# A change to a kernel

A Trainium2 kernel in Tile. Each change is traced through the code before it is run; then its result is given, and at the end why.

## The inputs

From the reference program:

~~~python
D_MODEL = 1024
BATCH = 1
SEQ = 256
DEPTH = 2
GRID_W = 64
CTX_LEN = 256
EPS = 1e-6
HA = 4
DKA = 128
DVA = 128
CONV_K = 3
CHUNK_A = 64
HB = 4
DKB = 64
DVB = 128
GATE_RANK = 16
GATE_NORM = 16.0
CHUNK_B = 16
HC = 4
DKC = 64
DVC = 128
Q_BLOCK = 128
ROPE_THETA = 10000.0
D_FF = 2816
N_EXPERTS = 8
TOP_K = 2
N_DENSE = (DEPTH + 1) // 2
N_MOE = DEPTH // 2
CONV_CH = 2 * HA * DKA + HA * DVA
IN_SIZES = (HA * DKA, HA * DKA, HA * DVA, HA * DVA, 2 * HA, 2 * HA,
            HB * DKB, HB * DKB, HB * DVB, HB * DVB, 2 * GATE_RANK,
            2 * HC * DKC, 2 * HC * DKC, HC * DVC,
            3 * D_MODEL)
IN_COLS = sum(IN_SIZES)
kernel_name = 'hybrid_deltanet_gla_diffattn_moe_dit'
_drawn_inputs = setup_inputs
def setup_inputs(seed: int = 0) -> dict:
    key = jax.random.key(seed)
    ks = iter(jax.random.split(key, 40))
    f32 = jnp.float32
    def nrm(shape, scale):
        return jax.random.normal(next(ks), shape, f32) * scale
    def gain(shape):
        return 1.0 + nrm(shape, 0.02)
    dt = jnp.exp(jax.random.uniform(next(ks), (DEPTH, 2, HA), f32, math.log(1e-3), math.log(1e-1)))
    return {
        'x': nrm((BATCH, SEQ, D_MODEL), 1.0),
        'c': nrm((BATCH, D_MODEL), 1.0),
        'ctx': nrm((BATCH, CTX_LEN, D_MODEL), 1.0),
        'c_ctx': nrm((D_MODEL,), 1.0),
        'w_mod': nrm((DEPTH, D_MODEL, 6 * D_MODEL), 0.5 * D_MODEL ** -0.5),
        'b_mod': nrm((DEPTH, 6 * D_MODEL), 0.01),
        'norm1_g': gain((DEPTH, D_MODEL)),
        'norm2_g': gain((DEPTH, D_MODEL)),
        'w_in': nrm((DEPTH, D_MODEL, IN_COLS), D_MODEL ** -0.5),
        'conv_a': nrm((DEPTH, CONV_K, CONV_CH), CONV_K ** -0.5),
        'a_log': jnp.log(jax.random.uniform(next(ks), (DEPTH, 2, HA), f32, 1.0, 16.0)),
        'dt_bias': dt + jnp.log(-jnp.expm1(-dt)),
        'gn_a': gain((DEPTH, DVA)),
        'w_gate2': nrm((DEPTH, 2, GATE_RANK, HB * DKB), GATE_RANK ** -0.5),
        'b_gate': nrm((DEPTH, 2, HB * DKB), 0.1),
        'gn_b': gain((DEPTH, DVB)),
        'lam_c': nrm((DEPTH, 4, DKC), 0.1),
        'gn_c': gain((DEPTH, DVC)),
        'w_o_a': nrm((DEPTH, HA * DVA, D_MODEL), (HA * DVA) ** -0.5),
        'w_o_b': nrm((DEPTH, HB * DVB, D_MODEL), (HB * DVB) ** -0.5),
        'w_o_c': nrm((DEPTH, HC * DVC, D_MODEL), (HC * DVC) ** -0.5),
        'w_out': nrm((DEPTH, D_MODEL, D_MODEL), D_MODEL ** -0.5),
        'ffn_w1': nrm((N_DENSE, D_MODEL, D_FF), D_MODEL ** -0.5),
        'ffn_w3': nrm((N_DENSE, D_MODEL, D_FF), D_MODEL ** -0.5),
        'ffn_w2': nrm((N_DENSE, D_FF, D_MODEL), D_FF ** -0.5),
        'router_w': nrm((N_MOE, D_MODEL, N_EXPERTS), D_MODEL ** -0.5),
        'moe_w1': nrm((N_MOE, N_EXPERTS, D_MODEL, D_FF), D_MODEL ** -0.5),
        'moe_w3': nrm((N_MOE, N_EXPERTS, D_MODEL, D_FF), D_MODEL ** -0.5),
        'moe_w2': nrm((N_MOE, N_EXPERTS, D_FF, D_MODEL), D_FF ** -0.5),
        'final_g': gain((D_MODEL,)),
    }
def setup_inputs(seed=0):
    import zlib
    import numpy as np
    out = dict(_drawn_inputs(seed))
    spreads = {}
    factors = {'norm1_g': 4.164,
     'norm2_g': 8.078,
     'gn_a': 6.517,
     'b_gate': 3.369,
     'gn_b': 5.965,
     'gn_c': 47.56,
     'final_g': 8.472}
    for name, (base, spread) in spreads.items():
        noise = np.random.default_rng([zlib.crc32(name.encode()), seed]).standard_normal(out[name].shape)
        drawn = base * np.exp(spread * noise) if base else spread * noise
        out[name] = __import__('jax').numpy.asarray(drawn.astype(out[name].dtype))
    for name, factor in factors.items():
        out[name] = (out[name] * factor).astype(out[name].dtype)
    return out
~~~

## The kernel

This version passes the check below. Parts that the changes do not touch are left out, as marked.

~~~python
import math
from contextlib import ExitStack
import numpy as np
import concourse.bass as bass
import concourse.tile as tile
from concourse import mybir
F32 = mybir.dt.float32
F32R = mybir.dt.float32r
U8 = mybir.dt.uint8
I32 = mybir.dt.int32
AF = mybir.ActivationFunctionType
OP = mybir.AluOpType
AX = mybir.AxisListType
DM = 1024
NT = 512
EPS = 1e-6
LEVELS = (64, 32, 16, 8, 4, 2, 1)
N_RAW = 3
N_CH, N_SM, N_SD, N_HL = 13, 8, 6, 3
MOE_RAW = (1, 0, 0)
MOE_PART = 3
MOE_PRE, MOE_AT = 6, 0
def _fm(a, k):
    return a.reshape(k, 128, a.shape[-1]).transpose(1, 0, 2)
def _rows(v):
    return np.broadcast_to(v.reshape(1, -1), (128, v.size))
PAR = {}
def _par_cols():
    o = 0
    sizes = [("cc", 16), ("fin", 8), ("rout", 64)]
    for l in range(2):
        sizes += [(f"bmod{l}", 48), (f"n1{l}", 8), (f"n2{l}", 8), (f"conv{l}", 36), (f"gna{l}", 1),
                  (f"gnb{l}", 1), (f"gnc{l}", 1), (f"alog{l}", 8), (f"dtb{l}", 8), (f"lam{l}", 4)]
    for n, s in sizes:
        PAR[n] = (o, o + s)
        o += s
    return o
PAR_W = _par_cols()
CST = {}
for _i, (_n, _s) in enumerate([("ident", 128), ("tri0", 128), ("tri1", 128), ("neg0", 128),
                               ("neg1", 128), ("perm", 128), ("iota", 128), ("cos", 256), ("sin", 256), ("e8", 8), ("sum4", 2)]):
    _o = max([v[1] for v in CST.values()], default=0)
    CST[_n] = (_o, _o + _s)
CST_W = max(v[1] for v in CST.values())
def _constants():
    t = np.arange(128)[:, None]
    x = np.arange(128)[None, :]
    c = np.zeros((128, CST_W), np.float32)
    def put(n, v):
        a, b = CST[n]
        c[:v.shape[0], a:b] = v
    put("ident", (t == x).astype(np.float32))
    put("tri0", (t <= x).astype(np.float32))
    put("tri1", (t >= x).astype(np.float32))
    put("neg0", np.where(t <= x, 0.0, -1000.0))
    put("neg1", np.where(t >= x, 0.0, -1000.0))
    put("sum4", (t % 32 == np.arange(2)[None, :]).astype(np.float32))
    put("iota", np.broadcast_to(x, (128, 128)).astype(np.float32))
    put("e8", np.broadcast_to(8.0 - np.arange(8), (128, 8)).astype(np.float32))
    perm = np.zeros((128, 128), np.float32)
    for m in range(128):
        if m % 32 < 16:
            perm[m + 16, m] = -1.0
        else:
            perm[m - 16, m] = 1.0
    put("perm", perm)
    tok = np.arange(256)
    inv = (np.float32(10000.0) ** (-np.arange(16, dtype=np.float32) / np.float32(16))).astype(np.float32)
    row = (tok // 64).astype(np.float32)
    col = (tok % 64).astype(np.float32)
    ang = np.zeros((128, 256), np.float32)
    for p in range(128):
        ang[p] = (row if p % 64 < 32 else col) * inv[p % 16]
    put("cos", np.cos(ang))
    put("sin", np.sin(ang))
# ... lines 76 to 94 left out
UNITS = ([(0, i) for i in range(2)] + [(512, i) for i in range(2)] + [(1024, i) for i in range(2)]
# ... lines 96 to 98 left out
U_QA, U_KA, U_VA, U_ZA, U_QB, U_KB, U_RB, U_QC, U_KC, U_VB, U_VC, U_G = 0, 2, 4, 6, 8, 9, 10, 12, 14, 16, 18, 20
# ... lines 100 to 105 left out
    def put(n, v):
        p, q = PAR[n]
        par[:, p:q] = v.reshape(128, q - p)
# ... lines 109 to 159 left out
class Prog:
    def __init__(self, tc, I, out, es, dbg=None, stop=None):
        self.tc, self.nc, self.I, self.out, self.dbg, self.stop = tc, tc.nc, I, out, dbg, stop
        self.cp = es.enter_context(tc.tile_pool(name="cst", bufs=1))
        self.st = es.enter_context(tc.tile_pool(name="stream", bufs=1))
        self.wk = es.enter_context(tc.tile_pool(name="work", bufs=1))
        self.pp = es.enter_context(tc.tile_pool(name="psum", bufs=1, space=bass.MemoryType.PSUM))
    def ch(self, shape, name, dt=F32):
        return self.wk.tile([128] + shape, dt, name=name, tag="c", bufs=N_CH)
    def sm(self, shape, name, dt=F32):
        return self.wk.tile([128] + shape, dt, name=name, tag="s", bufs=N_SM)
    def sd(self, shape, name, dt=F32):
        return self.wk.tile([128] + shape, dt, name=name, tag="d", bufs=N_SD)
    def ti(self, shape, name, dt=F32):
        return self.wk.tile([128] + shape, dt, name=name, tag="t", bufs=9)
    def pm(self, shape=(512,), name="pm"):
        return self.pp.tile([128] + list(shape), F32, name=name, tag="mm", bufs=3)
    def pq(self, shape=(512,), name="pq"):
        return self.pp.tile([128] + list(shape), F32, name=name, tag="q", bufs=5)
    def con(self, shape, name, dt=F32):
        return self.cp.tile(shape, dt, name=name, bufs=1)
    def dump(self, name, ap):
        if self.dbg is not None and name in self.dbg:
            self.nc.sync.dma_start(self.dbg[name], ap)
    def load(self, src, shape, tag="raw"):
        n = shape[0]
        if tag == "raw":
            r = self.st.tile([128] + shape, F32, name="raw", tag="raw", bufs=N_RAW)
        else:
            r = self.ch(shape, "rawc")
        self.nc.sync.dma_start(r, src.rearrange("p (a b) -> p a b", a=n))
        return r
    def part(self, v):
        nc = self.nc
        h = self.st.tile(list(v.shape), F32R, name="whi", tag="hi", bufs=N_HL)
        l = self.st.tile(list(v.shape), F32R, name="wlo", tag="lo", bufs=N_HL)
        nc.scalar.copy(h, v)
        nc.vector.tensor_sub(l, v, h.bitcast(F32))
        return h, l
    def split(self, hi, lo, src, n_src=None):
        self.nc.scalar.copy(hi, src)
        self.nc.vector.tensor_sub(lo, src, hi.bitcast(F32))
    def mm3(self, p, wh, wl, ah, al, first, last):
        mm = self.nc.tensor.matmul
        mm(p, wh, ah, start=first, stop=False)
        mm(p, wh, al, start=False, stop=False)
        mm(p, wl, ah, start=False, stop=last)
    def setup(self):
        nc, I = self.nc, self.I
        par = self.con([128, PAR_W], "par")
        nc.sync.dma_start(par[:, :PAR["bmod1"][0]], I["par"][:, :PAR["bmod1"][0]])
        self.P = lambda n: par[:, PAR[n][0]:PAR[n][1]]
# ... lines 212 to 230 left out
    def setup2(self):
        nc, I = self.nc, self.I
        nc.sync.dma_start(self.par[:, PAR["bmod1"][0]:], I["par"][:, PAR["bmod1"][0]:])
        mk = self.con([128, 900], "mk", U8)
        r = self.st.tile([128, 900], F32, name="raw", tag="raw", bufs=N_RAW)
# ... lines 236 to 240 left out
        for d in range(2):
            r = self.st.tile([128, 1152], F32, name="raw", tag="raw", bufs=N_RAW)
            nc.sync.dma_start(r, I["wl"][:, d])
            nc.scalar.copy(wl[:, d], r)
        self.wl = wl
        self.rt = self.con([128, 2, 8, 8], "rt", F32R)
# ... lines 247 to 264 left out
    def mod_unit(self, l, u, tag="raw"):
        nc = self.nc
        w = self.load(self.I["wmod"][l, u], [8, 256], tag)
        p = self.pm()
        for k in range(8):
            j = 32 * (k % 4)
            nc.tensor.matmul(p[j:j + 32, :256], self.cs[:, 2 * k:2 * k + 32], w[:, k], start=k < 4, stop=k >= 4)
        r = self.sd([256], "modr")
        nc.scalar.copy(r, p[:, :256])
        return l, u, r
    def mod_put(self, l, u, r):
        nc = self.nc
        q = self.pm()
        for a in range(2):
            nc.tensor.matmul(q[:, 2 * a:2 * a + 2], r[:, a * 128:(a + 1) * 128], self.C("sum4"), start=True, stop=True)
        b = self.P(f"bmod{l}")[:, 2 * u:2 * u + 2]
        nc.vector.tensor_add(self.mod[l][:, 2 * u:2 * u + 2, :], q[:, :4].rearrange("p (a b) -> p a b", a=2),
                             b[:, :, None].to_broadcast([128, 2, 2]))
    def mods(self, units, tag="raw"):
        prev = None
        for l, u in units:
            cur = self.mod_unit(l, u, tag)
            if prev:
                self.mod_put(*prev)
            prev = cur
            yield
        self.mod_put(*prev)
    def mod_a(self, l, i, k0=0, k1=8):
        nc = self.nc
        if (l, i) not in self.A:
            self.A[l, i] = self.con([128, 8, 2], f"A{l}{i}")
        s = (1 if i == 1 else 4) * 8
        n = k1 - k0
        nc.vector.scalar_tensor_tensor(self.A[l, i][:, k0:k1], self.mod[l][:, s + k0:s + k1], 1.0,
                                       self.P(f"n{i}{l}")[:, k0:k1, None].to_broadcast([128, n, 2]),
                                       op0=OP.add, op1=OP.mult)
    def exp_tables(self):
        self.tc.keep_in_program_order(self.nc.scalar.preload_act_table_set("natural_log_exp_and_others"))
    def sigmoid(self, dst, x):
        nc = self.nc
        nc.scalar.activation(dst, x, AF.Exp, scale=-1.0)
        nc.scalar.activation(dst, dst, AF.Ln, bias=self.one)
        nc.scalar.activation(dst, dst, AF.Exp, scale=-1.0)
    def rstd(self, ps, n, scale, bias=None):
        nc = self.nc
        t = self.sd([512], "rs")
        nc.scalar.activation(t[:, :n], ps, AF.Ln, bias=self.eps, scale=scale)
        nc.scalar.activation(t[:, :n], t[:, :n], AF.Exp, bias=self.zero if bias is None else bias, scale=-0.5)
        return t
    def norm_stats(self, x):
        nc = self.nc
        p = self.pq()
        for k in range(0, 8, 2):
            sq = self.sd([2, 256], "sq")
            nc.scalar.activation(sq, x[:, k:k + 2], AF.Square)
            for a in range(2):
                nc.tensor.matmul(p[:, :256], self.ones, sq[:, a], start=k + a == 0, stop=k + a == 7)
        return self.rstd(p[:, :256], 256, 1.0 / DM)
    def norm_only(self, xs):
        r = self.norm_stats(xs)
        for k in range(0, 8, 2):
            self.nc.vector.tensor_mul(xs[:, k:k + 2], xs[:, k:k + 2], r[:, None, :256].to_broadcast([128, 2, 256]))
    def norm_mod(self, l, i, x, c0, normed=False):
        nc = self.nc
        A = self.A[l, i]
        s = 0 if i == 1 else 24
        B = self.mod[l][:, s:s + 8]
        n = 512 - c0
        per = 2048 // n
        HH, HL = [], []
        for H, nm in ((HH, "hh"), (HL, "hl")):
# ... lines 336 to 340 left out
        for k in range(8):
            for (a, m, xs), r in zip(halves, rs):
# ... lines 343 to 348 left out
                nc.scalar.activation(HH[k][:, v], t[:, :256], AF.Identity, bias=B[:, k, m:m + 1],
                                     scale=A[:, k, m:m + 1])
                nc.vector.tensor_scalar(t[:, :256], t[:, :256], A[:, k, m:m + 1], B[:, k, m:m + 1],
                                        op0=OP.mult, op1=OP.add)
                nc.vector.tensor_sub(HL[k][:, v], t[:, :256], HH[k][:, v].bitcast(F32))
        return HH, HL
    def proj(self, l, u, H, c0=0, c1=512):
        hh, hl = H
        w = self.load(self.I["win"][l, u], [8, 256])
        for c in range(2):
            wh, wl = self.part(w[:, :, c * 128:(c + 1) * 128])
            p = self.pm()
            for k in range(8):
                self.mm3(p[:, :c1 - c0], wh[:, k], wl[:, k], hh[k][:, c0:c1], hl[k][:, c0:c1], k == 0, k == 7)
            yield p[:, :c1 - c0]
        next(self.todo, None)
    def proj_tok(self, l, u, H, dst):
        nc = self.nc
        hh, hl = H
        for c in range(2):
            w = self.load(self.I["win"][l, u + c], [8, 256])
            ws = [self.part(w[:, 4 * j:4 * j + 4]) for j in range(2)]
            for t in range(4):
                p = self.pm()
                s = slice(t * 128, (t + 1) * 128)
                for k in range(8):
                    wh, wl = ws[k // 4]
                    self.mm3(p[:, :256], hh[k][:, s], hl[k][:, s], wh[:, k % 4], wl[:, k % 4], k == 0, k == 7)
                nc.scalar.copy(dst[:, t, c * 256:(c + 1) * 256], p[:, :256])
            next(self.todo, None)
    def a_proj(self, l, H):
        nc = self.nc
        conv = self.P(f"conv{l}").rearrange("p (c k) -> p c k", k=3)
        T = {}
        for n, u0, c0 in (("k", U_KA, 0), ("v", U_VA, 0), ("q", U_QA, 256 * l)):
            nt = 512 - c0
            T[n] = self.ch([4, nt], n + "T")
            ct = {"q": 0, "k": 4, "v": 8}[n]
            for u in range(2):
                for c, p in enumerate(self.proj(l, u0 + u, H, c0)):
                    h = 2 * u + c
                    w = conv[:, ct + h]
                    acc = self.sm([512], "cv")
                    nc.scalar.activation(acc[:, :nt], p, AF.Copy, scale=w[:, 1:2])
                    av = acc[:, :nt].rearrange("p (s t) -> p s t", t=256)
                    pv = p.rearrange("p (s t) -> p s t", t=256)
                    nc.vector.scalar_tensor_tensor(av[:, :, 1:], pv[:, :, :255], w[:, 0:1], av[:, :, 1:],
                                                   op0=OP.mult, op1=OP.add)
                    nc.vector.scalar_tensor_tensor(av[:, :, :255], pv[:, :, 1:], w[:, 2:3], av[:, :, :255],
                                                   op0=OP.mult, op1=OP.add)
                    d = T[n][:, h]
                    self.sigmoid(d, acc[:, :nt])
                    nc.vector.tensor_mul(d, d, acc[:, :nt])
                    if n != "v":
                        sq = self.sd([512], "sq")
                        nc.scalar.activation(sq[:, :nt], d, AF.Square)
                        ps = self.pq()
                        nc.tensor.matmul(ps[:, :nt], self.ones, sq[:, :nt], start=True, stop=True)
                        rs = self.rstd(ps[:, :nt], nt, 1.0, self.lnq if n == "q" else None)
                        nc.vector.tensor_mul(d, d, rs[:, :nt])
        self.T = T
    def small_proj(self, l, H):
# ... lines 411 to 416 left out
        smt = self.con([48, 512], "smt")
        nc.scalar.copy(smt, p[:48])
        self.glr = smt
        q = self.pq((4, 48))
        for t in range(4):
            nc.tensor.transpose(q[:, t], smt[:, t * 128:(t + 1) * 128], self.C("ident")[:48, :48])
        X = self.sm([4, 16], "X")
# ... lines 424 to 427 left out
        nc.scalar.activation(ab, X, AF.Abs)
        nc.scalar.activation(ab, ab, AF.Exp, scale=-1.0)
        nc.scalar.activation(ab, ab, AF.Ln, bias=self.one)
        nc.vector.scalar_tensor_tensor(X, X, 0.0, ab, op0=OP.max, op1=OP.add)
# ... lines 432 to 436 left out
        D = {n: self.con([128, 2, 4, 4], n) for n in ("beta", "gc", "negc", "bk", "egl")}
        nc.scalar.activation(D["beta"], X[:, :, 0:8].rearrange("p t (d h) -> p d t h", d=2), AF.Exp, scale=-1.0)
        gd = g.rearrange("p t (d h) -> p d t h", d=2)
        c = self.pq((2, 2, 4, 4))
# ... lines 441 to 451 left out
    def a_rows(self, d, tt):
        R = self.pq((4, 128), "R")
        for h in range(4):
            self.nc.tensor.transpose(R[:, h], self.D["gc"][:, d, tt, h:h + 1].to_broadcast([128, 128]),
                                     self.C("ident"))
        return R
    def a_decay(self, d, tt, R):
        nc = self.nc
        E = self.sm([4, 128], "E")
        for h in range(4):
            nc.vector.scalar_tensor_tensor(E[:, h], R[:, h], self.D["gc"][:, d, tt, h:h + 1], self.C(f"neg{d}"),
                                           op0=OP.subtract, op1=OP.min)
        nc.scalar.activation(E, E, AF.Exp)
        return E
    def a_prep(self, l):
        nc, T, D = self.nc, self.T, self.D
        s = {"U": [self.ch([16, 128], f"U{d}") for d in range(2)], "v": self.ch([4, 4, 128], "vtok")}
        for tt in range(4):
            cs = slice(tt * 128, (tt + 1) * 128)
            p = self.pq((4, 128), "tp")
            for h in range(4):
                nc.tensor.transpose(p[:, h], T["v"][:, h, cs], self.C("ident"))
            nc.scalar.copy(s["v"][:, tt], p)
        for tt in range(4):
            cs = slice(tt * 128, (tt + 1) * 128)
            G = self.pq((4, 128), "G")
            for h in range(4):
                nc.tensor.matmul(G[:, h], T["k"][:, h, cs], T["k"][:, h, cs], start=True, stop=True)
            for d in range(2):
                E = self.a_decay(d, tt, self.a_rows(d, tt))
                for h in range(4):
                    nc.vector.scalar_tensor_tensor(s["U"][d][:, 4 * tt + h], G[:, h], D["beta"][:, d, tt, h:h + 1],
                                                   E[:, h], op0=OP.mult, op1=OP.mult)
        return s
    def a_inv(self, s):
        nc = self.nc
        U = s["U"]
        W1 = self.ch([2, 32, 32], "W1")
        W2 = self.ch([2, 32, 32], "W2")
        Dg, M, N, Y = W1[:, 0], W1[:, 1], W2[:, 0], W2[:, 1]
        nc.gpsimd.memset(Y, 0.0)
        nc.gpsimd.memset(Y.rearrange("p i j -> p (i j)")[:, 0:1024:33], 1.0)
        quad = [slice(b * 32, (b + 1) * 32) for b in range(4)]
        for d in range(2):
            for b, r in enumerate(quad):
# ... lines 497 to 499 left out
                else:
                    nc.scalar.copy(dst, src)
        nc.vector.transpose(M, Dg)
        dmb = self.dmask[:, :, None].to_broadcast([128, 32, 32])
        nc.scalar.copy(N, M)
        nc.vector.copy_predicated(N, dmb, M.rearrange("p i j -> p j i"))
        for c in range(31):
# ... lines 507 to 512 left out
        Z, Ps, Qs = M, Dg, N
        nc.scalar.copy(Z, Y)
        nc.vector.copy_predicated(Z, dmb, Y.rearrange("p i j -> p j i"))
        nc.vector.transpose(Ps, Z)
        nc.vector.transpose(Qs, Z.rearrange("p i j -> p j i"))
        for d in range(2):
            for b, r in enumerate(quad):
                dst, src = U[d][r, :, r], Ps[r, :, 16 * d:16 * d + 16].rearrange("p i m -> p m i")
                if b % 2:
                    nc.vector.tensor_copy(dst, src)
                else:
                    nc.scalar.copy(dst, src)
        Q = W1.rearrange("p a i j -> p (a i j)").rearrange("p (d m j) -> p d m j", d=2, m=16)
        nc.gpsimd.memset(Q, 0.0)
        for d in range(2):
            for b, r in enumerate(quad):
                c = slice((b % 2) * 32, (b % 2) * 32 + 32)
                dst, src = Q[r, d, :, c], Qs[r, :, 16 * d:16 * d + 16].rearrange("p i m -> p m i")
                if b % 2:
                    nc.vector.tensor_copy(dst, src)
                else:
                    nc.scalar.copy(dst, src)
        mm = nc.tensor.matmul
        for size in (32, 64):
            nm = 512 // size
            for m0 in range(0, 16, nm):
                for d in range(2):
                    ms = range(m0, m0 + nm)
                    mv = slice(m0, m0 + nm)
                    v = self.pq((nm, size), "v")
                    x = self.pq((nm, size), "x")
                    V = self.sm([nm, size], "V")
                    rng = []
                    for pr in range(64 // size):
                        r0 = pr * 2 * size
                        lo, hi = slice(r0, r0 + size), slice(r0 + size, r0 + 2 * size)
                        J, K = (lo, hi) if d == 0 else (hi, lo)
                        rng.append((J, K, slice(J.start % 64, J.start % 64 + size)))
                    for J, K, qj in rng:
                        for n, m in enumerate(ms):
                            mm(v[K, n], U[d][J, m, K], Q[J, d, m, qj], start=True, stop=True)
                        nc.scalar.copy(V[K], v[K])
                    for J, K, qj in rng:
                        for n, m in enumerate(ms):
                            mm(x[J, n], V[K, n], U[d][K, m, K], start=True, stop=True)
                        nc.vector.tensor_scalar(U[d][J, mv, K], x[J], -1.0, None, op0=OP.mult)
                    if size == 32:
                        J, K, qj = rng[d]
                        y = self.pq((nm, size), "y")
                        for n, m in enumerate(ms):
                            mm(y[K, n], U[d][K, m, K], V[K, n], start=True, stop=True)
                        nc.scalar.activation(Q[K, d, mv, qj], y[K], AF.Copy, scale=-1.0)
    def a_scan(self, l, s):
        nc, D, T = self.nc, self.D, self.T
        t0 = 2 * l
        ktok = self.ch([4, 4, 128], "ktok")
        oT = self.ch([4, 512 - 256 * l], "oTa")
        mm = nc.tensor.matmul
        bc = lambda n, d, tt: D[n][:, d, tt][:, :, None].to_broadcast([128, 4, 128])
        S = [None, None]
        wT = {}
        for tt in (0, 1, 3, 2):
            p = self.pq((4, 128), "tp")
            for h in range(4):
                nc.tensor.transpose(p[:, h], T["k"][:, h, tt * 128:(tt + 1) * 128], self.C("ident"))
            nc.scalar.copy(ktok[:, tt], p)
        order = [[0, 1, 2, 3], [1, 0, 3, 2]]
        def wt(i, d):
            tt = order[d][i]
            X = self.sm([4, 128], "Xs")
            nc.vector.tensor_mul(X, s["U"][d][:, 4 * tt:4 * tt + 4], bc("negc", d, tt))
            p = self.pq((4, 128), "w")
            for h in range(4):
                mm(p[:, h], ktok[:, tt, h], X[:, h], start=True, stop=True)
            wT[d] = self.sm([4, 128], "wT")
            nc.scalar.copy(wT[d], p)
        for i in range(4):
            for d in range(2):
                tt = order[d][i]
                out = tt >= t0
                qs = slice((tt - t0) * 128, (tt - t0 + 1) * 128)
                if i:
                    wt(i, d)
                V = self.pq((4, 128), "V")
                for h in range(4):
                    mm(V[:, h], s["U"][d][:, 4 * tt + h], s["v"][:, tt, h], start=True, stop=not i)
                    if i:
                        mm(V[:, h], wT[d][:, h], S[d][:, h], start=False, stop=True)
                if i < 3:
                    vk = self.sm([4, 128], "vk")
                    nc.vector.tensor_mul(vk, V, bc("bk", d, tt))
                    sp = self.pq((4, 128), "sp")
                    for h in range(4):
                        mm(sp[:, h], ktok[:, tt, h], vk[:, h], start=True, stop=True)
                if out:
                    vn = self.sm([4, 128], "vn")
                    nc.vector.tensor_mul(vn, V, bc("beta", d, tt))
                    R = self.a_rows(d, tt)
                    AT = self.a_decay(d, tt, R)
                    QK = self.pq((4, 128), "QK")
                    for h in range(4):
                        mm(QK[:, h], T["k"][:, h, tt * 128:(tt + 1) * 128], T["q"][:, h, qs], start=True, stop=True)
                    nc.vector.tensor_mul(AT, QK, AT)
                    if i:
                        qe = self.sm([4, 128], "qe")
                        nc.scalar.activation(qe, R, AF.Exp)
                        nc.vector.tensor_mul(qe, qe, T["q"][:, :, qs])
                    o = self.pq((4, 128), "o")
                    for h in range(4):
                        if i:
                            mm(o[:, h], S[d][:, h], qe[:, h], start=True, stop=False)
                        mm(o[:, h], vn[:, h], AT[:, h], start=not i, stop=True)
                    if i % 2 == 0:
                        nc.scalar.copy(oT[:, :, qs], o)
                    else:
                        nc.vector.tensor_add(oT[:, :, qs], oT[:, :, qs], o)
                if i < 3:
                    Sn = self.sm([4, 128], "S")
                    if not i:
                        nc.scalar.copy(Sn, sp)
                    else:
                        for h in range(4):
                            nc.vector.scalar_tensor_tensor(Sn[:, h], S[d][:, h], D["egl"][:, d, tt, h:h + 1],
                                                           sp[:, h], op0=OP.mult, op1=OP.add)
                    S[d] = Sn
        return oT
    def head_out(self, l, oT, gn, H, u, name):
        nc = self.nc
        c0 = 256 * l
        n = 512 - c0
        if l == 0:
            yh = self.ch([4, 512], "yh", F32R)
            yl = self.ch([4, 512], "yl", F32R)
        else:
            y = self.ch([2, 4, 256], "yhl", F32R)
            yh, yl = y[:, 0], y[:, 1]
        for h in range(4):
            o = oT[:, h]
            if u is not None and h % 2 == 0:
                pz = self.proj(l, u + h // 2, H, c0)
            sq = self.sd([512], "sq")
            nc.scalar.activation(sq[:, :n], o, AF.Square)
            ps = self.pm()
            nc.tensor.matmul(ps[:, :n], self.ones, sq[:, :n], start=True, stop=True)
            if u is None:
                rs = self.rstd(ps[:, :n], n, 1.0 / 128)
                nc.vector.scalar_tensor_tensor(o, o, gn, rs[:, :n], op0=OP.mult, op1=OP.mult)
            else:
                pv = next(pz)
                z = self.sd([512], "z")
                nc.scalar.activation(z[:, :n], pv, AF.Exp, scale=-1.0)
                nc.vector.scalar_tensor_tensor(o, o, gn, pv, op0=OP.mult, op1=OP.mult)
                nc.scalar.activation(z[:, :n], z[:, :n], AF.Ln, bias=self.one)
                nc.scalar.activation(sq[:, :n], ps[:, :n], AF.Ln, bias=self.eps, scale=1.0 / 128)
                nc.vector.scalar_tensor_tensor(z[:, :n], sq[:, :n], 0.5, z[:, :n], op0=OP.mult, op1=OP.add)
                nc.scalar.activation(z[:, :n], z[:, :n], AF.Exp, scale=-1.0)
                nc.vector.tensor_mul(o, o, z[:, :n])
            self.split(yh[:, h], yl[:, h], o)
        if self.dbg is not None and f"{name}{l}" in self.dbg:
            nc.sync.dma_start(self.dbg[f"{name}{l}"][:, :, c0:512], oT)
        return yh, yl
    def delta(self, l, H):
        self.small_proj(l, H)
        self.a_proj(l, H)
        s = self.a_prep(l)
        self.qkB, self.vB = self.ch([2, 2, 512], "qkB"), self.ch([4, 512], "vB")
        self.a_inv(s)
        return self.a_scan(l, s)
    def gla_proj(self, l, H):
        nc = self.nc
        q0 = 256 * l
        qk = self.qkB
        for n, u, c0, sc in ((0, U_QB, q0, 0.125), (1, U_KB, 0, 1.0)):
            for c, p in enumerate(self.proj(l, u, H, c0)):
                nc.scalar.activation(qk[:, n, c, c0:512], p, AF.Copy, scale=sc)
        vB = self.vB
        self.proj_tok(l, U_VB, H, vB)
        return qk, vB
    def gla(self, l, H, qkv):
        nc = self.nc
        mm = nc.tensor.matmul
        qk, vB = qkv
        oT = self.ch([4, 512 - 256 * l], "oTb")
        S = [None, None]
        G = {}
        bg = self.con([128, 512], "bg")
        nc.sync.dma_start(bg, self.I["bg"][l])
        w2 = self.con([32, 512], "w2t")
        nc.sync.dma_start(w2, self.I["w2g"][:, l * 512:(l + 1) * 512])
        def logdecay(tt):
            p = self.pq()
            nc.tensor.matmul(p, self.glr[0:32, tt * 128:(tt + 1) * 128], w2,
                             start=True, stop=True)
            x = self.sm([512], "gx")
            nc.vector.tensor_add(x, p, bg)
            e = self.sm([512], "ge")
            nc.scalar.activation(e, x, AF.Abs)
            nc.scalar.activation(e, e, AF.Exp, scale=-1.0)
            nc.scalar.activation(e, e, AF.Ln, bias=self.one)
            nc.vector.scalar_tensor_tensor(x, x, 0.0, e, op0=OP.min, op1=OP.subtract)
            self.split(gg[:, tt % 2, 0], gg[:, tt % 2, 1], x)
            G[tt] = gg[:, tt % 2]
        for g in range(2):
            out = l == 0 or g == 1
            gg = self.ch([2, 2, 512], "gg", F32R)
            logdecay(2 * g)
            logdecay(2 * g + 1)
            for i in range(2):
                first = g == 0 and i == 0
                last = g == 1 and i == 1
                for d in range(2):
                    t = i if d == 0 else 1 - i
                    tt = 2 * g + t
                    cs = slice(tt * 128, (tt + 1) * 128)
                    Sn = None if last else self.sm([2, 128], "Sb")
                    q = [qk[:, 0, hp, cs] for hp in range(2)]
                    k = [qk[:, 1, hp, cs] for hp in range(2)]
                    rows = [slice(0, 64), slice(64, 128)]
                    egl = [None, None]
                    kq = self.sm([4, 128], "kq")
                    kt, qe = [kq[:, 0], kq[:, 1]], [kq[:, 2], kq[:, 3]]
                    if out:
                        AT = self.sm([2, 2, 128], "ATb")
                        if d:
                            nc.gpsimd.memset(AT, 0.0)
                        for a, r in enumerate(rows if d == 0 else ()):
                            p = self.pq((2, 128), "dg")
                            for hp in range(2):
                                mm(p[:, hp], k[hp][r], q[hp][r], start=True, stop=True)
                            nc.vector.scalar_tensor_tensor(AT[:, :, a], p, 2.0,
                                                           self.C("ident")[:, None].to_broadcast([128, 2, 128]),
                                                           op0=OP.mult, op1=OP.mult)
                    for j, (c0, c1) in enumerate(((0, 3), (3, 6), (6, 9)) if out else ((0, 2),)):
                        FK, FQ = [None, None], [None, None]
                        for hp in range(2):
                            gs = slice(d * 256 + hp * 128, d * 256 + (hp + 1) * 128)
                            f = self.pq((3, 128), "F")
                            w = self.wl[:, d, c0 * 128:c1 * 128]
                            fv = f[:, :c1 - c0]
                            mm(fv, G[tt][:, 0, gs], w, start=True, stop=False)
                            mm(fv, G[tt][:, 1, gs], w, start=False, stop=True)
                            F = self.sm([3, 128], "Fe")
                            nc.scalar.activation(F[:, :c1 - c0], fv, AF.Exp, scale=1.0 / 16)
                            if j == 0:
                                if not last:
                                    kg = self.sm([128], "kg")
                                    nc.vector.tensor_mul(kg, k[hp], F[:, 1])
                                    tp = self.pq((128,), "tp")
                                    nc.tensor.transpose(tp, kg, self.C("ident"))
                                    nc.scalar.copy(kt[hp], tp)
                                    egl[hp] = self.ti([1], "eglb")
                                    nc.gpsimd.tensor_copy(egl[hp], F[:, 0, 127:128] if d == 0 else F[:, 0, 0:1])
                                if out and not first:
                                    nc.vector.tensor_mul(qe[hp], q[hp], F[:, 0])
                            if out:
                                ls = ((0,), (1, 2, 3), (4, 5, 6))[j]
                                n = len(ls)
                                Fj = F[:, 2:3] if j == 0 else F
                                FQ[hp] = self.sm([3, 2, 64], "zq")
                                for a, r in enumerate(rows):
                                    nc.gpsimd.memset(FQ[hp][rows[1 - a], :n, a], 0.0)
                                    for x, li in enumerate(ls):
                                        side = lambda v: v[r].rearrange("p (n t s) -> p n t s", t=2,
# ... lines 776 to 794 left out
                    if out:
                        for a, r in enumerate(rows):
                            o = self.pq((2, 128), "ob")
                            for hp in range(2):
                                h = 2 * hp + a
                                mm(o[:, hp], vB[:, tt, h * 128:(h + 1) * 128], AT[:, hp, a], start=True, stop=first)
                                if not first:
                                    mm(o[:, hp], S[d][r, hp], qe[hp][r], start=False, stop=True)
                            ov = oT[:, a:4:2, cs.start - 256 * l:cs.stop - 256 * l]
                            if i == 0:
                                nc.scalar.copy(ov, o)
                            else:
                                nc.vector.tensor_add(ov, ov, o)
                    if not last:
                        sp = self.pq((2, 128), "sp")
                        for hp in range(2):
                            for a, r in enumerate(rows):
                                h = 2 * hp + a
                                mm(sp[r, hp], kt[hp][:, r], vB[:, tt, h * 128:(h + 1) * 128], start=True, stop=True)
                            if first:
                                nc.scalar.copy(Sn[:, hp], sp[:, hp])
                            else:
                                nc.vector.scalar_tensor_tensor(Sn[:, hp], S[d][:, hp], egl[hp], sp[:, hp],
                                                               op0=OP.mult, op1=OP.add)
                    S[d] = Sn
        return oT
    def diff_proj(self, l, H):
        nc = self.nc
        q0 = 256 * l
        mm = nc.tensor.matmul
        T = []
        for n, u0, c0, sc in (("q", U_QC, q0, 0.125), ("k", U_KC, 0, 1.0)):
            t = self.ch([4, 512 - c0], n + "C")
            T.append(t)
            for u in range(2):
                for c, p in enumerate(self.proj(l, u0 + u, H, c0)):
                    h = 2 * u + c
                    if c0 == 0:
                        nc.scalar.activation(t[:, h, 0:256], p[:, 0:256], AF.Copy, scale=sc)
                    raw = self.sd([256], "ra")
                    nc.scalar.activation(raw, p[:, 256 - c0:512 - c0], AF.Copy, scale=sc)
                    pp = self.pm()
                    mm(pp[:, :256], self.C("perm"), raw, start=True, stop=True)
                    r2 = self.sd([256], "rb")
                    nc.vector.tensor_mul(r2, pp[:, :256], self.C("sin"))
                    nc.vector.tensor_mul(raw, raw, self.C("cos"))
                    nc.vector.tensor_add(t[:, h, 256 - c0:512 - c0], raw, r2)
        q, k = T
        vC = self.ch([4, 512], "vC")
        self.proj_tok(l, U_VC, H, vC)
        return q, k, vC
    def diff(self, l, H, qkv):
        nc = self.nc
        mm = nc.tensor.matmul
        q, k, vC = qkv
        oT = self.ch([4, 512 - 256 * l], "oTc")
        for qt in range(2 * l, 4):
            nk = 256 if qt < 2 else 512
            cs = slice((qt - 2 * l) * 128, (qt - 2 * l + 1) * 128)
            o = self.pq((4, 128), "oc")
            for h in range(4):
                E, r = [], self.ti([4], "r")
                for m in range(2):
                    ms = slice(64 * m, 64 * m + 64)
                    p = self.pq()
                    mm(p[:, :nk], q[ms, h, cs], k[ms, h, :nk], start=True, stop=True)
                    nc.vector.tensor_reduce(r[:, m:m + 1], p[:, :nk], axis=AX.X, op=OP.max)
                    nc.vector.tensor_scalar(r[:, m:m + 1], r[:, m:m + 1], -1.0, None, op0=OP.mult)
                    e = self.sm([512], "e")
                    nc.scalar.activation(e[:, :nk], p[:, :nk], AF.Exp, bias=r[:, m:m + 1],
                                         accum_out=r[:, 2 + m:3 + m])
                    E.append(e[:, :nk])
                nc.vector.reciprocal(r[:, 2:4], r[:, 2:4])
                nc.vector.tensor_mul(r[:, 3:4], r[:, 3:4], self.nlam[l])
                nc.vector.tensor_scalar(E[0], E[0], r[:, 2:3], None, op0=OP.mult)
                nc.vector.scalar_tensor_tensor(E[0], E[1], r[:, 3:4], E[0], op0=OP.mult, op1=OP.add)
                tp = self.pq((4, 128), "tp")
                for j in range(nk // 128):
                    nc.tensor.transpose(tp[:, j], E[0][:, j * 128:(j + 1) * 128], self.C("ident"))
                PT = self.sm([4, 128], "PT")
                nc.scalar.copy(PT[:, :nk // 128], tp[:, :nk // 128])
                for j in range(nk // 128):
                    mm(o[:, h], vC[:, j, h * 128:(h + 1) * 128], PT[:, j], start=j == 0, stop=j == nk // 128 - 1)
            nc.scalar.copy(oT[:, :, cs], o)
        return oT
    def residual(self, x, k, p, c0, gate):
        nc = self.nc
        for a, b, m in ((0, 256, 1), (256, 512, 0)):
            if a < c0:
                continue
            xv = x[a // 256][:, k]
            nc.vector.scalar_tensor_tensor(xv, p[:, a - c0:b - c0], gate[:, k, m:m + 1], xv, op0=OP.mult, op1=OP.add)
    def merge(self, l, j, H, y, m):
        nc = self.nc
        c0 = 256 * l
        n = 512 - c0
        yh, yl = y
        for pr in range(4):
            sg = []
            for c, p in enumerate(self.proj(l, U_G + 3 * pr + j, H, c0)):
                s = self.sd([512], "sg")
                self.sigmoid(s[:, :n], p)
                sg.append(s[:, :n])
            w = self.load(self.I["wo"][l, pr, j], [4, 256])
            for c in range(2):
                wh, wl = self.part(w[:, :, c * 128:(c + 1) * 128])
                p = self.pm()
                for i in range(4):
                    self.mm3(p[:, :n], wh[:, i], wl[:, i], yh[:, i], yl[:, i], i == 0, i == 3)
                mv = m[2 * pr + c]
                if j == 0:
                    nc.vector.tensor_mul(mv, sg[c], p[:, :n])
                else:
                    nc.vector.tensor_mul(sg[c], sg[c], p[:, :n])
                    nc.gpsimd.tensor_add(mv, mv, sg[c])
    def wide(self, l, name, dt=F32):
        n = 512 - 256 * l
        per = 2048 // n
        ts = [self.ch([per, n], name, dt) for _ in range(8 // per)]
        return [ts[k // per][:, k % per] for k in range(8)]
    def mix_out(self, l, m, x):
        c0 = 256 * l
        n = 512 - c0
        mh, ml = self.wide(l, "mh", F32R), self.wide(l, "ml", F32R)
        for k in range(8):
            self.split(mh[k], ml[k], m[k])
# ... lines 921 to 955 left out
    def route(self, H):
# ... lines 957 to 965 left out
        lt = self.sm([256], "lt")
        nc.scalar.copy(lt[:8], p[:8, :256])
        q = self.pq((2, 8))
        for t in range(2):
            nc.tensor.transpose(q[:, t], lt[:8, t * 128:(t + 1) * 128], self.C("ident")[:8, :8])
        R = {n: self.con([128, 2, 8], n) for n in ("lg", "oh1", "oh2", "sel", "gate", "pos")}
# ... lines 972 to 1009 left out
        for n, h in enumerate((hh, hl)):
            t_ = self.ch([2, 1024], "ht", F32R)
            for t in range(2):
                for j in range(2):
                    p = self.pq((4, 128))
                    for k in range(4):
                        nc.tensor.transpose(p[:, k], h[4 * j + k][:, t * 128:(t + 1) * 128].bitcast(F32),
                                            self.C("ident"))
                    copy = nc.vector.tensor_copy if j else nc.scalar.copy
                    copy(t_[:, t, j * 512:(j + 1) * 512], p.rearrange("p a b -> p (a b)"))
            ht.append(t_)
        self.ht = ht
    def moe_loads(self, n):
        for _ in range(n):
            src, shape = next(self.srcs)
            tag = "raw" if MOE_RAW[self.n_raw] else "c"
            self.n_raw = (self.n_raw + 1) % len(MOE_RAW)
            self.asked.append(self.load(src, shape, tag))
    def moe_next(self):
        if not self.asked:
            self.moe_loads(1)
        return self.asked.pop(0)
    def moe_start(self):
        def srcs():
            I, prev = self.I, None
            for e in range(8):
                for fb in range(11):
                    for j in range(2):
                        yield I["m13"][e, fb, j], [4, 512]
                    if prev:
                        yield I["m2"][prev], [2, 1024]
                    prev = e, fb
            yield I["m2"][prev], [2, 1024]
# ... lines 1043 to 1045 left out
    def part_moe(self, v):
        self.n_part = (self.n_part + 1) % (N_HL + len(self.places))
        if self.n_part < N_HL:
            return self.part(v)
        t = self.places[self.n_part - N_HL]
        h, l = (t[:, i].rearrange("p (a b) -> p a b", a=v.shape[1]) if len(v.shape) == 3 else t[:, i]
                for i in range(2))
        self.split(h, l, v)
        return h, l
    def experts(self, base, x):
# ... lines 1056 to 1061 left out
        HG = [[[self.sm([2, 256], "hg", F32R) for _ in range(4)] for _ in range(2)], None]
        def gather(e):
# ... lines 1064 to 1070 left out
            for a in range(2):
                for t in range(2):
                    nc.tensor.transpose(p[:, a, t * 128:(t + 1) * 128], oh[:, t, a].bitcast(F32), self.C("ident"))
            nc.scalar.copy(ohT, p)
            q = self.pm((2,))
            for a in range(2):
# ... lines 1077 to 1086 left out
            for k in range(0, 8, 2):
                for n in range(2):
# ... lines 1089 to 1096 left out
                    else:
                        nc.scalar.copy(hg[n][k // 2], p)
                yield
        def up(e, fb):
# ... lines 1101 to 1114 left out
        def down(e, fb, s):
# ... lines 1116 to 1120 left out
            m = self.sd([2, 2, 128], "mt", F32R)
            nc.scalar.copy(m[:, 0], tp)
            nc.vector.tensor_sub(m[:, 1], tp, m[:, 0].bitcast(F32))
            w = self.moe_next()
# ... lines 1125 to 1147 left out
        G, Y = {}, {}
# ... lines 1149 to 1156 left out
                prev = (e, fb, s)
                if e == 0 and MOE_AT <= fb < MOE_AT + MOE_PART:
                    self.places.append(self.ch([2, 1024], "wp", F32R))
                if fb == 2 and e:
                    back(e - 1)
                if fb == 4 and e % 2 and e < 7:
                    nxt = gather(e + 1)
                if nxt:
                    next(nxt, None)
            if e == 6 and not base:
                R["cnt"] = self.con([128, 1], "cnt", I32)
                self.tc.keep_in_program_order(nc.vector.tensor_copy(R["cnt"], R["most"]))
        down(*prev)
        back(7)
    def moe(self, x, H):
        nc, tc = self.nc, self.tc
        self.route(H)
        self.experts(0, x)
        self.final(x)
        with tc.If(nc.values_load(self.R["cnt"][0:1, 0:1], min_val=0, max_val=256) > 128):
            self.moe_start()
            self.experts(128, x)
            self.final(x)
    def load_x(self):
        x = [self.ch([8, 256], f"x{j}") for j in range(2)]
        for j in range(2):
            self.nc.sync.dma_start(x[j], self.I["x"][j])
        return x
    def run(self):
        nc = self.nc
        self.setup()
        x = None
        todo = self.mods([(0, 4 * (i % 2) + i // 2) for i in range(8)], "c")
        for i, _ in enumerate(todo):
            if i == 0:
                x = self.load_x()
            if i in (1, 2):
                self.norm_only(x[i - 1])
            if i and i % 2 == 0:
                self.mod_a(0, 1, i - 2, i)
        self.mod_a(0, 1, 6, 8)
        for l in range(2):
            H = self.norm_mod(l, 1, x, 0, l == 0)
            if l == 0:
                self.setup2()
            if self.stop == "norm":
                break
            oa = self.delta(l, H)
            self.todo = self.mods([(l, u) for u in range(8, 24)] + [(1, u) for u in range(8)] * (l == 0))
            qkv = self.gla_proj(l, H)
            ob = self.gla(l, H, qkv)
            y = self.head_out(l, oa, self.P(f"gna{l}"), H, U_ZA, "a")
            if self.stop == "a":
                break
            m = self.wide(l, "m")
            self.merge(l, 0, H, y, m)
            qkv = self.diff_proj(l, H)
            oc = self.diff(l, H, qkv)
            y = self.head_out(l, ob, self.P(f"gnb{l}"), H, U_RB, "b")
            if self.stop == "b":
                break
            self.merge(l, 1, H, y, m)
            y = self.head_out(l, oc, self.A["gnc", l], H, None, "c")
            if self.stop == "c":
                break
            self.merge(l, 2, H, y, m)
            if l == 0:
                x = self.load_x()
            for _ in self.todo:
                pass
            self.mod_a(l, 2)
            if l == 0:
                self.mod_a(1, 1)
            self.mix_out(l, m, x)
            for j in range(2):
                self.dump(f"xm{l}{j}", x[j])
            if self.stop == "merge":
                break
            if l == 0:
                H = self.norm_mod(l, 2, x, 0)
                self.ffn(x, H)
                for j in range(2):
                    self.dump(f"xf{j}", x[j])
                self.exp_tables()
                if self.stop == "l0":
                    break
            else:
                H = self.norm_mod(l, 2, x, 256)
                self.moe_start()
                self.moe_loads(MOE_PRE)
                self.moe(x[1], H)
    def final(self, x):
        nc = self.nc
        self.exp_tables()
        rs = self.norm_stats(x)
        o = self.ch([8, 256], "o")
        for k in range(8):
            nc.vector.scalar_tensor_tensor(o[:, k], x[:, k], self.P("fin")[:, k:k + 1], rs[:, :256],
                                           op0=OP.mult, op1=OP.mult)
            if k % 2:
                nc.sync.dma_start(self.out[:, k - 1:k + 1], o[:, k - 1:k + 1])
def program(tc, I, out, dbg=None, stop=None):
    with ExitStack() as es:
        Prog(tc, I, out, es, dbg, stop).run()
def kernel(**inputs):
    import concourse.bacc as _bacc
    from concourse.bass_utils import run_bass_kernel_spmd as _run
# ... lines 1264 to 1266 left out
    for name, a in packed.items():
        a = np.ascontiguousarray(a)
        arrays[f"in_{name}_dram"] = a
        args[name] = nc.dram_tensor(f"in_{name}_dram", a.shape, mybir.dt.from_np(a.dtype), kind="ExternalInput").ap()
    out = nc.dram_tensor("out_0_dram", (128, 8, 256), F32, kind="ExternalOutput").ap()
    with tile.TileContext(nc) as tc:
        program(tc, args, out)
    r = _run(nc, [arrays], core_ids=[0])
# ... lines 1275 to 1277 left out
~~~

## The check

Each version is built for the chip and then run in the instruction-level simulator with its race detector on. The run must end, and the outputs must be finite and agree with the reference within bounds. A version can fail by a data race, a semaphore race, a deadlock, NaN or inf, wrong values, a read of memory that it has not written, or a refusal by the build. The simulator fills memory that was never written with NaN and refuses most reads of bytes that still belong to an earlier tile. Tile gives a tile its slot at its first write; tiles of one tag take their slots in the order in which the code first writes them, while other ready work may be reordered; a deadlock over slots is found when the kernel is built. The race detector takes semaphore waits and drains, with what follows from them, as order. Queue order serves between TensorE's matmuls and transposes, except in the row-tile case below; on another engine it does not order a compute instruction's write after an earlier compute instruction's read, whatever the distance. It also counts as data races, when nothing orders them, two engines on one PSUM bank and 32-partition quadrant, reads included; two matmuls from different row tiles of one tiling mode into one bank and quadrant; and two Pool instructions in which different Q7 cores both read or both write the same 16 partitions, the cores being counted from each operand's start partition. A wait on an engine's compute instruction covers its earlier compute instructions. Most reads of SBUF or PSUM bytes last written under another tensor's name are refused, padding included.

## Change 1, to the kernel above

~~~diff
--- before.py
+++ after.py
@@ -571,6 +571,7 @@
         bc = lambda n, d, tt: D[n][:, d, tt][:, :, None].to_broadcast([128, 4, 128])
         S = [None, None]
         wT = {}
+        self.first = None
         for tt in (0, 1, 3, 2):
             p = self.pq((4, 128), "tp")
             for h in range(4):
@@ -623,7 +624,9 @@
                             mm(o[:, h], S[d][:, h], qe[:, h], start=True, stop=False)
                         mm(o[:, h], vn[:, h], AT[:, h], start=not i, stop=True)
                     if i % 2 == 0:
-                        nc.scalar.copy(oT[:, :, qs], o)
+                        ins = nc.scalar.copy(oT[:, :, qs], o)
+                        if self.first is None:
+                            self.first = ins
                     else:
                         nc.vector.tensor_add(oT[:, :, qs], oT[:, :, qs], o)
                 if i < 3:
@@ -676,6 +679,8 @@
         self.a_proj(l, H)
         s = self.a_prep(l)
         self.qkB, self.vB = self.ch([2, 2, 512], "qkB"), self.ch([4, 512], "vB")
+        self.nc.gpsimd.tensor_copy(self.qkB[:, 0, 0, 0:1], s["v"][:, 3, 0, 0:1])
+        self.nc.gpsimd.tensor_copy(self.vB[:, 0, 0:1], s["v"][:, 3, 0, 0:1])
         self.a_inv(s)
         return self.a_scan(l, s)
     def gla_proj(self, l, H):
@@ -715,8 +720,9 @@
         for g in range(2):
             out = l == 0 or g == 1
             gg = self.ch([2, 2, 512], "gg", F32R)
-            logdecay(2 * g)
-            logdecay(2 * g + 1)
+            with self.tc.issue_after(self.first.ins):
+                logdecay(2 * g)
+                logdecay(2 * g + 1)
             for i in range(2):
                 first = g == 0 and i == 0
                 last = g == 1 and i == 1
~~~

### Trace

1. The hunks, in order.
 - `self.first = None` at the head of `a_scan`: Python state only.
 - The copy of `o` into `oT` is kept in `self.first` the first time. It touches tag "c" tile `oTa` and a "q" PSUM tile, as before.
 - Two Pool copies in `delta`, before `a_inv`: one column each of `qkB` and `vB` (tag "c", 13 slots), read from `vtok`.
 - `with self.tc.issue_after(self.first.ins)` around the two `logdecay` calls: scheduling edges on ScalarE.

2. Is `self.first` always set before `gla` reads it? Layer 0: `t0 = 0`, so i=0, d=0, tt=0 is an output trip and `i % 2 == 0` takes the copy. Layer 1: `t0 = 2`; i=0 and i=1 visit only tiles 0 and 1, and i=2, d=0 gives tt=2, again the copy branch. `self.delta(l, H)` precedes `self.gla(l, H, qkv)` in `run`, so the value belongs to the same layer.

3. Can the new edges close a cycle? They run from the `oTa` copy to the `Abs`, `Exp`, `Ln` and `nc.scalar.copy` of `logdecay`, all on ScalarE and later in the code. `a_scan` reads neither `gg` nor `G`, so nothing before that copy needs `logdecay`. Edges in program order alone make no cycle.

4. Are the Pool copies legal and ordered? Both operands are fp32 in SBUF, `[128, 1]`; the Trainium skill bars Pool only from PSUM. `s["v"][:, 3, 0, 0:1]` is written by `nc.scalar.copy(s["v"][:, tt], p)` at tt=3. The later writes of `qkB` and `vB` over the same columns are tracked by Tile as write after write. Values: `gla_proj` overwrites the touched columns, or, for `qk[:, 0, c, c0:512]` with c0=256, leaves a column below 256 that layer 1 does not use, since `out` needs g=1 there.

5. What else do the copies alter? They are now the first writes of `qkB` and `vB`. Previously the `tile()` calls stood there, but the slots were taken in `gla_proj`, after `a_scan`. Now both slots are taken before those of `a_inv`. Tag "c" therefore has to be counted.

6. Layer 0 count. `x` is last read in `norm_mod` and loaded afresh later, so it is gone. H at n=512 has per = 4: two tiles for `hh`, two for `hl`, 4 in all. The allocation lines in `norm_mod` are left out; `per = 2048 // n` and the same idiom in `wide` give this count. Then kT, vT, qT make 7; U0, U1, vtok make 10. vT ends with the transposes of `a_prep`: 9. With `qkB` and `vB`: 11. `W2` and `W1`: 13. It fits exactly. After `a_inv` these two give way to `ktok` and `oTa`, 13 again.

7. Layer 1 count. `load_x` runs only for `l == 0`, so `x[1]` stays live: `self.mix_out(l, m, x)` and `self.moe(x[1], H)` use it after `delta`. `x[0]` may leave after `norm_mod`. Live: x[1] 1; H, again called with c0=0, 4 (total 5); kT and qT 7; U0, U1, vtok 10; vT released. `qkB` and `vB` bring 12. The smaller `qT` still takes a whole slot.

8. `a_inv` in layer 1 then writes `nc.gpsimd.memset(Y, 0.0)`, giving `W2` slot 13. The next, `W1`, holds `Dg` and `M` and is the 14th. Could any holder leave first? U0 and U1 are rewritten in `a_inv` and read in `a_scan`. kT feeds the `ktok` transposes and QK; qT feeds QK; vtok feeds `mm(V[:, h], ...)`; all follow `a_inv`. H is read by `gla_proj` and the merges. `qkB` and `vB` are read in `gla`. `W2` receives N from `nc.scalar.copy(N, M)`, and M lies in `W1`. Every holder's release waits, through `a_inv`, on `W1`. The partly left-out Dg lines do not alter this: `nc.vector.transpose(M, Dg)` needs `W1` in any case.

9. Does the same count clear the earlier code? Without the early writes layer 1 stands at 10 + 2 = 12 in `a_inv` and 10 + 2 = 12 in `a_scan`, inside 13. The two early slots are what exceeds the limit.

10. Weighing: the operands, values and edges close. The slot cycle in layer 1 holds on every schedule and is met at the build, before any race could be observed. The forecast is a deadlock over tag "c" slots.

Verdict before the run: it deadlocks (chance of passing: 5 in 100).

### Result

The version deadlocked.

~~~text
DeadlockException: Deadlock detected!
Tile W1_10061 (needed by I-10065, InstTensorCopy from kernel.py::501) is waiting for a slot of tag 'c' of pool 'work' (bufs=13); all of that tag's slots are held by U0_9890, U1_9891, W2_10062, hh_9174, hh_9175, hl_9176, hl_9177, kT_9367, qT_9705, qkB_10057, vB_10058, vtok_9892, x1_6550.
Tile whi_12085 (needed by I-12087, InstTensorCopy from kernel.py::196) is waiting for a slot of tag 'hi' of pool 'stream' (bufs=3); all of that tag's slots are held by whi_11954, whi_11997, whi_12042.
Tile raw_12210 (needed by I-12211, InstDMACopy from kernel.py::190) is waiting for a slot of tag 'raw' (without tag= or offset=, a tile's tag is its name) of pool 'stream' (bufs=3); all of that tag's slots are held by raw_12040, raw_12125, raw_12193.
If the tiles on a line above must be live at the same time, raise bufs= for their tag or give some of them another tag.
  line 1278, in kernel: with tile.TileContext(nc) as tc:
~~~

## Trying a fix

Steps 7 and 8 found it: the message's 13 holders of tag 'c' are the layer 1 tiles, x1_6550 through W2_10062, and W1_10061 is the 14th. With `bufs` kept at 13, one early claim goes in layer 1; keeping qkB_10057 serves gla_proj's first writes, so vB waits.

~~~diff
--- before.py
+++ after.py
@@ -681,5 +681,6 @@
         self.qkB, self.vB = self.ch([2, 2, 512], "qkB"), self.ch([4, 512], "vB")
         self.nc.gpsimd.tensor_copy(self.qkB[:, 0, 0, 0:1], s["v"][:, 3, 0, 0:1])
-        self.nc.gpsimd.tensor_copy(self.vB[:, 0, 0:1], s["v"][:, 3, 0, 0:1])
+        if l == 0:
+            self.nc.gpsimd.tensor_copy(self.vB[:, 0, 0:1], s["v"][:, 3, 0, 0:1])
         self.a_inv(s)
         return self.a_scan(l, s)
~~~

Layer 1 now holds 11 slots before a_inv; W2 and W1 make 13, and ktok and oTa later replace those two. vB is first written in gla_proj, as before the change. Layer 0 keeps both claims at 13. Both counts have no slack, and the issue_after edges have not yet run to the end, so a hidden fault remains possible but unlikely. Chance of passing: 88 in 100.

The patched version passed the check.

The run confirms that one early slot fewer in layer 1 lets the build finish and the check pass with `N_CH` at 13; the patched version was not run on a chip. It gives up the early claim of `vB` in layer 1, and with it the chance for `proj_tok` to fill that tile early. Guarding the `qkB` copy instead would free a slot as well.

## Why change 1 failed

Tile gives a tile its slot at its first write, so the Pool copies, not the `tile()` calls beside them, moved `qkB` and `vB` ahead of `W2` and `W1` in tag "c". Before the change both were first written in `gla_proj`, after `a_scan`, and `a_inv` in layer 1 had a slot to spare. The lines for tags 'hi' and 'raw' were consequences: the patch touches neither tag, and they are gone.

On a chip. The build stops while the instructions are being ordered, so no program exists and nothing reaches a chip.

The trace in hindsight. The forecast of a deadlock was right. Steps 7 and 8 decided it, and the message bears out their count, including the four H tiles, which settles the doubt over the left-out allocation lines of `norm_mod` in step 6, and the release of `vT`. Step 6's 13 in 13 for layer 0 agrees with the patched version, which keeps both early copies there and passes. Step 8 also rested on partly left-out lines of `a_inv`, which the message's copy into `W1` bears out.

To carry over. When an edit adds an early write to a tile, count that tile's tag from the new first write, layer by layer, against `bufs`, including tiles of other phases that stay live in one layer only, such as `x1` here. A count above `bufs` is a deadlock only where every holder's release waits, directly or through other instructions, on the tile that has no slot; otherwise that tile only waits for a slot.
